# A change to a kernel

A Trainium2 kernel in Tile. Each change is traced through the code before it is run; then its result is given, and at the end why.

## The inputs

From the reference program:

~~~python
D_MODEL = 1024
BATCH = 1
SEQ = 2048
DEPTH = 1
DEC_BATCH = 1
DEC_SEQ = 64
PAST_LEN = 512
CHUNK = 64
D_MIX = D_MODEL
SSM_WIDTH = D_MIX // 2
SSM_GROUP = 16
SSM_GROUPS = SSM_WIDTH // SSM_GROUP
SSM_STATE = 64
SSM_BLOCK = 128
ATTN_WIDTH = D_MIX - SSM_WIDTH
HEAD_DIM = 64
N_HEADS = ATTN_WIDTH // HEAD_DIM
Q_BLOCK = 128
ATTN_SCALE = HEAD_DIM ** -0.5
NORM_EPS = 1e-6
IN_WIDTH = 2 * SSM_WIDTH + 4 * ATTN_WIDTH + N_HEADS
IN_SPLITS = [SSM_WIDTH, 2 * SSM_WIDTH, 2 * SSM_WIDTH + ATTN_WIDTH, 2 * SSM_WIDTH + 2 * ATTN_WIDTH,
             2 * SSM_WIDTH + 3 * ATTN_WIDTH, 2 * SSM_WIDTH + 4 * ATTN_WIDTH]
kernel_name = 'hymba_s5_fox_stream_step'
~~~

The reference program's inputs, by name, type and shape:

~~~text
x_prompt: float32 [1, 2048, 1024]
x_sample: float32 [1, 64, 1024]
cache_k: float32 [1, 1, 512, 8, 64]
cache_v: float32 [1, 1, 512, 8, 64]
cache_logf: float32 [1, 1, 512, 8]
state_ssm_re: float32 [1, 1, 32, 64]
state_ssm_im: float32 [1, 1, 32, 64]
c_prompt: float32 [1, 1024]
c_sample: float32 [1, 1024]
w_ada: float32 [1, 1024, 3072]
b_ada: float32 [1, 3072]
norm_g: float32 [1, 1024]
w_in: float32 [1, 1024, 3080]
b_f: float32 [1, 8]
q_norm_g: float32 [1, 64]
k_norm_g: float32 [1, 64]
ssm_log_dt: float32 [1, 32]
ssm_a_re: float32 [1, 32, 64]
ssm_a_im: float32 [1, 32, 64]
ssm_b_re: float32 [1, 32, 64, 16]
ssm_b_im: float32 [1, 32, 64, 16]
ssm_c_re: float32 [1, 32, 16, 64]
ssm_c_im: float32 [1, 32, 16, 64]
ssm_d: float32 [1, 32, 16]
w_glu: float32 [1, 512, 512]
b_glu: float32 [1, 512]
w_out: float32 [1, 1024, 1024]
~~~

## The kernel

This version passes the check below. Parts that the changes do not touch are left out, as marked.

~~~python
import math
from contextlib import ExitStack
from types import SimpleNamespace
import concourse.bass as bass
import concourse.tile as tile
from concourse import mybir
F32 = mybir.dt.float32
F32R = mybir.dt.float32r
BF16 = mybir.dt.bfloat16
AF = mybir.ActivationFunctionType
ALU = mybir.AluOpType
AX = mybir.AxisListType
PSUM = bass.MemoryType.PSUM
DRAM = bass.MemoryType.DRAM
P = 128
D = 1024
KT = D // P
SEQ = 2048
DEC = 64
NT = SEQ + DEC
PAST = 512
G = 32
NS = 64
PG = 16
SW = 512
H = 8
# ... lines 27 to 29 left out
NEG = -1e30
PI = math.pi
TC = 8
NCH = SEQ // TC
NCS = DEC // TC
# ... lines 35 to 42 stand in the diff
AHEAD = 2000
GATE_AT = 1
SETUP_AT = 3
LOGF_AT = 7
S5_STEPS = 3
# ... lines 48 to 55 left out
R_A1 = (110.25, 200)
R_GLU = (24, 62)
R_CST = (200, 207.75)
class Region:
    def __init__(self, nc, *segs, bufs=1):
        self.nc = nc
        self.segs = []
        self.add(segs)
        self.bufs = bufs
        self.rings = {}
    def add(self, segs):
        self.segs += [[int(1024 * a), int(1024 * b)] for a, b in segs]
    def take(self, n):
        for s in self.segs:
            if s[1] - s[0] >= n:
                s[0] += n
# ... lines 72 to 78 stand in the diff
        if key not in self.rings:
            self.ring(key, -(-n // 32) * 32, bufs or self.bufs)
        size, i, slots, made = self.rings[key]
        self.rings[key][1] += 1
        assert n <= size
        at = slots[i % len(slots)]
        if (at, n, dtype) not in made:
            made[at, n, dtype] = self.nc.alloc_sbuf_tensor_at(
                "%s_%d_%d" % (key, at, len(made)), [P, math.prod(shape[1:])], dtype, offset=SBUF + at).ap()
        return shaped(made[at, n, dtype], shape, dtype)
class Banks:
    def __init__(self, mem, *banks):
        self.banks = [mem[b] for b in banks]
    def tile(self, shape, dtype, name=None, tag=None):
        t = self.hold()
        self.free(t)
        return shaped(t[:, :math.prod(shape[1:])], shape, dtype)
    def hold(self):
        return self.banks.pop(0)
    def free(self, t):
        self.banks.append(t)
# ... lines 100 to 108 left out
def Step(tc, a, o, ctx):
    nc = tc.nc
    V, S, PL, PE = nc.vector, nc.scalar, nc.gpsimd, nc.tensor
    def pool(name, bufs=1, space=None, es=ctx, **kw):
        if space is not None:
            kw["space"] = space
        return es.enter_context(tc.tile_pool(name=name, bufs=bufs, **kw))
    def bc(ap, shape):
        return ap.to_broadcast(shape)
    def padd(out, x, y, op=ALU.add):
        PL.tensor_tensor(out, x, y, op=op)
# ... lines 120 to 125 left out
    k_p = o["k_p"][0, 0].rearrange("t h d -> t (h d)")
    v_p = o["v_p"][0, 0].rearrange("t h d -> t (h d)")
    k_s = o["k_s"][0, 0].rearrange("t h d -> t (h d)")
    v_s = o["v_s"][0, 0].rearrange("t h d -> t (h d)")
    ck = a["cache_k"][0, 0].rearrange("t h d -> t (h d)")
    cv = a["cache_v"][0, 0].rearrange("t h d -> t (h d)")
# ... lines 132 to 136 left out
    dram = pool("dram", 1, DRAM)
    u_d = dram.tile([NT, SW], F32, name="u_d")
    q_d = dram.tile([NT, SW], F32, name="q_d")
    z_d = dram.tile([D, NT], F32, name="z_d")
    ys_d = dram.tile([NT, SW], F32, name="ys_d")
    ma_d = dram.tile([SW, NT], F32, name="ma_d")
# ... lines 143 to 150 stand in the diff
    PL.affine_select(out=ident, in_=ident, compare_op=ALU.not_equal, fill=1.0, base=0,
                     pattern=[[-1, P]], channel_multiplier=1)
    identr = cst.tile([P, P], F32R, name="identr")
    V.tensor_copy(identr, ident)
    identb = cst.tile([P, P], BF16, name="identb")
    V.tensor_copy(identb, ident)
    ones = cst.tile([P, P], F32, name="ones")
    V.memset(ones, 1.0)
    triu = cst.tile([P, P], F32, name="triu")
# ... lines 160 to 177 stand in the diff
                     pattern=[[-1, P]], channel_multiplier=1)
    PL.affine_select(out=rj, in_=rj, compare_op=ALU.not_equal, fill=-1.0, base=-64,
                     pattern=[[-1, P]], channel_multiplier=1)
    kg = cst.tile([P, HD], F32, name="kg")
    qg = cst.tile([P, HD], F32, name="qg")
    bfb = cst.tile([P, H], F32, name="bfb")
    def params():
        nc.sync.dma_start(bfb, a["b_f"][0].partition_broadcast(P))
        nc.sync.dma_start(kg, a["k_norm_g"][0].partition_broadcast(P))
        nc.sync.dma_start(qg, a["q_norm_g"][0].partition_broadcast(P))
        V.tensor_scalar(qg, qg, HD ** -0.5, None, op0=ALU.mult)
    mhalf = cst.tile([P, 1], F32, name="mhalf")
    V.memset(mhalf, -0.5)
    mcol = cst.tile([P, 52], F32, name="mcol")
    gsc = cst.tile([P, KT, 2], F32, name="gsc")
    shf = cst.tile([P, KT, 2], F32, name="shf")
# ... lines 194 to 200 stand in the diff
            V.tensor_copy(hi, x)
        else:
            S.copy(hi, x)
        if el is V:
            V.tensor_tensor(lo, x, hi, op=ALU.subtract)
        else:
            padd(lo, x, hi, ALU.subtract)
# ... lines 208 to 211 left out
    def table(name):
        seen = [i for i in nc.cur_bb.bb.instructions if isinstance(i, mybir.InstActivation) and i.func in old]
# ... lines 214 to 218 left out
    def logexp(out, x, func, **kw):
        tc.add_manual_dep(S.activation(out, x, func, **kw).ins, both[0].name, nosync)
    both = []
    def mm3(ps, ah, al, bh, bl, first, last):
        PE.matmul(ps, ah, bh, start=first, stop=False)
        PE.matmul(ps, ah, bl, start=False, stop=False)
        PE.matmul(ps, al, bh, start=False, stop=last)
# ... lines 226 to 228 left out
        nc, V, S, PL, PE, a = e.nc, e.V, e.S, e.PL, e.PE, e.a
        self.e = e
        self.sb = sb = Region(e.nc, R_S5C)
        self.wp = Region(e.nc, (R_S5K[0], R_S5U[1] - 4), (18, 36), (54, 72), bufs=4)
        self.ps = Banks(e.psum, 5, 6, 7)
        rows = sb.tile([P, P], F32, name="rows")
# ... lines 235 to 242 left out
        pt = self.ps.tile([P, 512], F32, name="pt")
# ... lines 244 to 249 left out
        V.tensor_scalar(sg, th, 0.5, 0.5, op0=ALU.mult, op1=ALU.add)
# ... lines 251 to 263 left out
        nc, V, S, PL, PE = e.nc, e.V, e.S, e.PL, e.PE
        mt = self.mt
        w = self.wp.tile([P, KT, 512], F32, name="wada")
        for k2 in range(2):
# ... lines 268 to 271 left out
        pm = self.ps.tile([P, 512], F32, name="pm")
# ... lines 273 to 279 left out
            pt = self.ps.tile([P, 512], F32, name="pt")
# ... lines 281 to 286 left out
                pt = self.ps.tile([P, 512], F32, name="pt")
                PE.matmul(pt[:32], self.sel[:, s], ms, start=True, stop=True)
                gt = self.sb.tile([1, 512], F32, name="gt", bufs=2)
# ... lines 290 to 299 left out
class InProj:
# ... lines 301 to 307 left out
        self.ps = Banks(e.psum, 2, 3, 4)
# ... lines 309 to 317 left out
        nc, V, S = e.nc, e.V, e.S
        xs = []
        for t0, r, s in self.tiles(g)[i0:i0 + 2]:
# ... lines 321 to 331 left out
        nc, V, S, PL, PE = e.nc, e.V, e.S, e.PL, e.PE
        hi = self.ht.tile([P, KT, 576], F32R, tag="hi", name="hi")
        lo = self.ht.tile([P, KT, 576], F32R, tag="lo", name="lo")
        self.h[g] = (hi, lo)
        ts = self.tiles(g)
# ... lines 337 to 344 left out
                pt = self.pst.tile([P, 2, 256], F32, tag="tr", name="tr")
# ... lines 346 to 357 left out
        hi, lo = [], []
# ... lines 359 to 372 left out
    def natural(self, kind, part, gs, w=None):
        e = self.e
        nc, V, S, PL, PE = e.nc, e.V, e.S, e.PL, e.PE
        base = {"u": 0, "q": 1024, "k": 1536, "v": 2048}[kind] + 256 * part
        f = kind == "u" and part == 0
        wh, wl, n = w or self.weights([base] + ([3072] if f else []), [256] + ([8] if f else []))
        c0 = 256 * part
        for g in gs:
            hi, lo = self.h[g]
            ts = self.tiles(g)
            for i, (t0, r, s) in enumerate(ts):
                pm = self.ps.tile([P, 512], F32, tag="mm", name="mm")
# ... lines 385 to 392 left out
                else:
# ... lines 394 to 396 left out
                    S.activation(t[:r], pm[:r, :256], AF.Square)
                    V.tensor_reduce(ss[:r], tv, axis=AX.X, op=ALU.add)
                    e.rsq(ss[:r], ss[:r], HD)
                    gw = e.qg if kind == "q" else e.kg
                    V.tensor_tensor(tv, pv, e.bc(ss[:r].unsqueeze(2), [r, 4, HD]), op=ALU.mult)
                    V.tensor_tensor(tv, tv, gw[:r].unsqueeze(1).to_broadcast([r, 4, HD]), op=ALU.mult)
# ... lines 403 to 409 stand in the diff
        wh, wl, n = self.weights([base], [256])
        for g in gs:
            hi, lo = self.h[g]
            for c in range(2):
                row = 256 * part + P * c
                for t0, w in ([(0, 512)] if g < 3 else [(0, 288), (288, 288)]):
                    pm = self.ps.tile([P, 512], F32, tag="mm", name="mm")
                    for k in range(KT):
                        cs = slice(c * P, c * P + P)
                        e.mm3(pm[:, :w], wh[k][:, cs], wl[k][:, cs], hi[:, k, t0:t0 + w], lo[:, k, t0:t0 + w],
                              k == 0, k == KT - 1)
                    th = self.ev.tile([P, 512], F32, tag="th", name="th")
                    if e.both:
                        V.tensor_scalar(th[:, :w], pm[:, :w], -40.0, None, op0=ALU.max)
                        e.logexp(th[:, :w], th[:, :w], AF.Exp, scale=-1.0)
                        e.logexp(th[:, :w], th[:, :w], AF.Ln, bias=1.0)
                        e.logexp(th[:, :w], th[:, :w], AF.Exp, scale=-1.0)
                        V.scalar_tensor_tensor(th[:, :w], th[:, :w], 2.0, pm[:, :w], op0=ALU.mult, op1=ALU.mult)
                    else:
# ... lines 429 to 434 stand in the diff
        sb = self.ev
        lf = e.lf
        ab = sb.tile([P, 17, H], F32, tag="lab", name="lab", bufs=1)
        S.activation(ab, lf, AF.Abs)
        e.logexp(ab, ab, AF.Exp, scale=-1.0)
        e.logexp(ab, ab, AF.Ln, bias=1.0)
        V.scalar_tensor_tensor(lf, lf, 0.0, ab, op0=ALU.min, op1=ALU.subtract)
# ... lines 442 to 447 left out
        for src, n, c0 in ((lf, 16, 0), (cl, 5, 16)):
            w = n * H
            sv = src[:, :n].rearrange("p t h -> p (t h)")
            pc = ps.tile([P, 512], F32, name="pc")
            PE.matmul(pc[:, :w], e.triu, sv, start=True, stop=True)
            pt = ps.tile([P, 512], F32, name="pt")
            PE.matmul(pt[:, :w], e.ones, sv, start=True, stop=True)
            off = sb.tile([P, 16, H], F32, tag="off", name="off", bufs=1)
# ... lines 456 to 467 stand in the diff
        self.cp = Region(e.nc, R_S5C)
        self.kp = Region(e.nc, R_S5K, bufs=2)
        self.wk = Region(e.nc, R_S5W, bufs=2)
        self.up = Region(e.nc, R_S5U, R_X, bufs=2)
        self.ps = Banks(e.psum, 5, 6, 7)
    def setup(self):
        e = self.e
        nc, V, S, PL, PE, a = e.nc, e.V, e.S, e.PL, e.PE, e.a
        cp = self.cp
        sb = Region(e.nc, (R_S5K[0], R_S5U[1]))
        def tl(name, shape, p=sb):
            return p.tile([P] + shape, F32, name=name)
        rows = tl("prow", [4, P])
# ... lines 481 to 488 left out
        pt = self.pst.tile([P, 512], F32, tag="tr", name="tr")
# ... lines 490 to 499 left out
        def ts(out, x, s1, s2=None, op0=ALU.mult, op1=ALU.add):
# ... lines 501 to 509 left out
        S.activation(self.r8, lam, AF.Exp, scale=float(TC))
        ang = tl("ang", [G])
        tt(ang, aim, dt, ALU.mult)
        kk = tl("kk", [G])
        ts(kk, ang, 1.0 / (2 * PI))
        ts(kk, kk, 12582912.0, op0=ALU.add)
# ... lines 516 to 536 left out
        hs = tl("hs", [G])
        S.activation(hs, ang, AF.Sin, scale=0.5)
# ... lines 539 to 565 left out
        r0 = (tl("wa", [G]), tl("wb", [G]))
# ... lines 567 to 637 left out
            pt = self.pst.tile([P, 512], F32, tag="tr", name="tr")
# ... lines 639 to 650 left out
        nc, V, S, PL, PE = e.nc, e.V, e.S, e.PL, e.PE
        gs = slice(GS * s, GS * s + GS)
# ... lines 653 to 661 left out
        pt = self.pst.tile([P, 512], F32, tag="tr", name="tr")
# ... lines 663 to 672 left out
        pt = self.pst.tile([P, 512], F32, tag="tr", name="tr")
# ... lines 674 to 676 left out
        kd = wk.tile([P, 2 * TC - 1, PG], F32, tag="kd", name="kd", bufs=1)
# ... lines 678 to 695 left out
        for eng, out, x, y, op in ((V, co, bi, br, ALU.subtract), (PL, si, br, bi, ALU.add)):
            ov = out[:, :, 0:NCH].rearrange("p g (a b) -> p g a b", b=16)
            tmp = wk.tile(sh, F32, tag="tmp", name="tmp", bufs=1)
# ... lines 699 to 723 left out
        nc, V, S, PL, PE = e.nc, e.V, e.S, e.PL, e.PE
# ... lines 725 to 732 left out
            pt = self.pst.tile([P, 512], F32, tag="tr", name="tr")
# ... lines 734 to 768 left out
        V.tensor_tensor(aa, aa, bb, op=ALU.add)
# ... lines 770 to 772 left out
        nc, V, S, PL, PE = e.nc, e.V, e.S, e.PL, e.PE
# ... lines 774 to 797 left out
    def final(self):
        e = self.e
        nc, V, S, PL, PE = e.nc, e.V, e.S, e.PL, e.PE
# ... lines 801 to 804 left out
        pt = self.pst.tile([P, 512], F32, tag="tr", name="tr")
# ... lines 806 to 808 left out
        V.tensor_copy(xo[:2 * G], pt[:2 * G, :P])
        for s, n in enumerate("ps"):
            nc.sync.dma_start(e.o["re_" + n].rearrange("l b g n -> (l b g) n"), xo[G * s:G * s + G, 0:64])
            nc.sync.dma_start(e.o["im_" + n].rearrange("l b g n -> (l b g) n"), xo[G * s:G * s + G, 64:128])
# ... lines 813 to 896 stand in the diff
        if qt < 4:
            nc.sync.dma_start(qn, e.q_d[512 * qt:512 * qt + 512, c].rearrange("(t p) c -> p t c", p=P))
# ... lines 899 to 949 stand in the diff
        lead = None
        for j, (dst, lhs, rhs) in enumerate(ops):
            with ExitStack() as c:
                if lead is not None:
                    c.enter_context(e.tc.issue_after(lead.ins))
                    c.enter_context(e.tc.high_priority(offset=AHEAD))
                x = e.PE.matmul(dst, lhs, rhs, start=first and j < 2, stop=last and j >= n - 2, skip_group_check=True)
            lead = lead or x
    def attend(self, hp, qt, pieces, q):
# ... lines 959 to 1022 stand in the diff
        e.logexp(w[:, :n], pt[:, :n], AF.Ln, scale=2.0)
        e.logexp(w[:, :n], w[:, :n], AF.Exp, scale=-1.0)
# ... lines 1025 to 1036 stand in the diff
            hp, qt = order[i]
            for kd in kinds(qt):
                if (hp, kd) not in kv:
                    last = max(j for j, t in enumerate(order) if t[0] == hp and kd in kinds(t[1]))
                    kv[hp, kd] = yield from self.keys(hp, kd, last)
            first[i] = [kv[hp, kd] for kd in kinds(qt)], (yield from self.queries(hp, qt, i))
# ... lines 1043 to 1056 stand in the diff
                a = operands(i + 1) if i + 1 < len(order) else iter(())
                n = na[i + 1] if i + 1 < len(order) else 0
                d = b = 0
                for wait in guard(i):
                    yield wait
                    b += not wait
                    while not wait and d < n * b / nb[i]:
                        wait = next(a, None)
                        d += not wait
# ... lines 1066 to 1110 stand in the diff
                    count -= 1
            next(main, None)
            self.cur = i + 1
        for _ in ahead:
            pass
class Glu:
# ... lines 1117 to 1121 left out
    def steps(self):
        e = self.e
        nc, V, S, PL, PE = e.nc, e.V, e.S, e.PL, e.PE
# ... lines 1125 to 1127 left out
        for k in range(0, 4, 2):
            st = wk.tile([P, 2, SW], F32, tag="yn", name="wgs", bufs=1)
            nc.sync.dma_start(st, e.w_glu[P * k:P * k + 256].rearrange("(k p) c -> p k c", p=P))
            e.split(st, wh[:, k:k + 2], wl[:, k:k + 2])
        for t0, w in self.groups:
# ... lines 1133 to 1141 left out
                pt = self.pst.tile([P, 2, 256], F32, tag="tr", name="gtr")
# ... lines 1143 to 1153 left out
            for j in range(2):
# ... lines 1155 to 1160 left out
                for c in range(2):
                    cs = slice((2 * j + c) * P, (2 * j + c + 1) * P)
                    for k in range(4):
                        _, yh, yl = yt[k // 2]
# ... lines 1165 to 1172 left out
                e.logexp(xw, xw, AF.Exp, scale=-1.0)
                e.pmul(xw, xw, yt[j][0][:, :, :w])
                e.pmul(xw, xw, z[:, :, :w])
                nc.sync.dma_start(e.ms_d[256 * j:256 * j + 256, t0:t0 + w].rearrange("(k p) t -> p k t", p=P), xw)
                yield
class Out:
# ... lines 1179 to 1185 stand in the diff
        e = self.e
        for k in range(KT):
            for n in range(2):
                h, l = (self.mem[0].tile([P, 512], F32R, name="o%s%d%d" % (x, k, n)) for x in "hl")
                st = self.mem[0].tile([P, 512], F32, name="ost", bufs=3)
                e.nc.sync.dma_start(st, e.w_out[P * k:P * k + P, 512 * n:512 * n + 512])
# ... lines 1192 to 1194 left out
    def steps(self, tiles):
        e = self.e
        nc, V, S, PL, PE = e.nc, e.V, e.S, e.PL, e.PE
        wk = self.mem[1]
        for i in tiles:
            t0, r, s = (P * i, P, 0) if i < 16 else (SEQ, DEC, 1)
# ... lines 1201 to 1226 left out
def body(tc, a, o):
    with ExitStack() as top:
        e = Step(tc, a, o, top)
        ip = InProj(e)
        s5 = S5(e)
        ip.pst = s5.pst = Banks(e.psum, 0, 1)
# ... lines 1233 to 1241 left out
        kc = {}
        done = [0]
# ... lines 1244 to 1257 left out
        for half in ((0, 1), (2, 3)):
# ... lines 1259 to 1266 left out
            for part in range(10):
# ... lines 1268 to 1270 left out
                if not half[0] and part == SETUP_AT:
                    s5.setup()
                    kc.update({0: s5.consts(0), 1: s5.consts(1)})
                if half[0] and part == LOGF_AT:
                    while done[0] <= NSET:
                        s5_step()
# ... lines 1277 to 1291 stand in the diff
        "c_sample", "w_ada", "b_ada", "norm_g", "w_in", "b_f", "q_norm_g", "k_norm_g", "ssm_log_dt", "ssm_a_re",
        "ssm_a_im", "ssm_b_re", "ssm_b_im", "ssm_c_re", "ssm_c_im", "ssm_d", "w_glu", "b_glu", "w_out"]
_OUTS = [("y_p", (1, SEQ, D)), ("y_s", (1, DEC, D)), ("k_p", (1, 1, SEQ, H, HD)), ("v_p", (1, 1, SEQ, H, HD)),
         ("lf_p", (1, 1, SEQ, H)), ("re_p", (1, 1, G, NS)), ("im_p", (1, 1, G, NS)), ("k_s", (1, 1, DEC, H, HD)),
         ("v_s", (1, 1, DEC, H, HD)), ("lf_s", (1, 1, DEC, H)), ("re_s", (1, 1, G, NS)), ("im_s", (1, 1, G, NS))]
# ... lines 1297 to 1306 left out
    for i, (name, shape) in enumerate(_OUTS):
# ... lines 1308 to 1312 left out
~~~

## The check

Each version is built for the chip and then run in the instruction-level simulator with its race detector on. The run must end, and the outputs must be finite and agree with the reference within bounds. A version can fail by a data race, a semaphore race, a deadlock, NaN or inf, wrong values, a read of memory that it has not written, or a refusal by the build. The simulator fills memory that was never written with NaN and refuses most reads of bytes that still belong to an earlier tile. Tile gives a tile its slot at its first write; tiles of one tag take their slots in the order in which the code first writes them, while other ready work may be reordered; a deadlock over slots is found when the kernel is built.

## Change 1, to the kernel above

~~~diff
--- before.py
+++ after.py
@@ -35,8 +35,7 @@
 GS = 2
 NSET = G // GS
 SBUF = 16512
-BUFS = dict(kn=2, kx=2, qn=2, q1=1, q2=2, sa=4, s1=5, s2=4, kw=8, ks=28, vt=8, p=9)
-LEAD = 60
+LEAD = 25
 PVG = 2
 DIV = 2
 GL = 16
@@ -72,7 +71,7 @@
                 return s[0] - n
         raise ValueError("region too small for %d bytes: %s" % (n, self.segs))
     def ring(self, tag, size, bufs):
-        self.rings[tag] = [size, 0, [self.take(size) for _ in range(bufs)], {}]
+        self.rings.setdefault(tag, [size, 0, [], {}])[2].extend(self.take(size) for _ in range(bufs))
     def tile(self, shape, dtype, name=None, tag=None, bufs=None):
         n = math.prod(shape[1:]) * (2 if dtype == BF16 else 4)
         key = tag or name
@@ -143,8 +142,10 @@
     ms_d = dram.tile([SW, NT], F32, name="ms_d")
     gt_d = dram.tile([2, D], F32, name="gt_d")
     kd_d = dram.tile([NSET, 32 * GS * (2 * TC - 1), PG], F32, name="kd_d")
+    cb_d = dram.tile([H, 21 * P], F32, name="cb_d")
     cst = Region(nc, R_CST)
-    psum = [pool("bank%d" % i, 1, PSUM).tile([P, 512], F32, name="bank%d" % i) for i in range(8)]
+    twin = [pool("twin%d" % i, 1, PSUM).tile([P, 1024], F32, name="twin%d" % i) for i in range(4)]
+    psum = [twin[i // 2][:, 512 * (i % 2):512 * (i % 2) + 512] for i in range(8)]
     tmp = Region(nc, (0, 2))
     ident = cst.tile([P, P], F32, name="ident")
     PL.memset(ident, 0.0)
@@ -160,18 +161,22 @@
     PL.memset(triu, 1.0)
     PL.affine_select(out=triu, in_=triu, compare_op=ALU.is_ge, fill=0.0, base=0,
                      pattern=[[1, P]], channel_multiplier=-1)
-    mskf = tmp.tile([P, P], F32, name="mskf")
-    V.memset(mskf, 0.0)
-    PL.affine_select(out=mskf, in_=mskf, compare_op=ALU.is_ge, fill=NEG, base=0,
-                     pattern=[[-1, P]], channel_multiplier=1)
-    m_qk = cst.tile([P, P], BF16, name="m_qk")
-    V.tensor_copy(m_qk, mskf)
-    mskt = tmp.tile([P, P], F32, name="mskt")
-    V.memset(mskt, 0.0)
-    PL.affine_select(out=mskt, in_=mskt, compare_op=ALU.is_ge, fill=NEG, base=0,
-                     pattern=[[1, P]], channel_multiplier=-1)
-    m_kq = cst.tile([P, P], BF16, name="m_kq")
-    V.tensor_copy(m_kq, mskt)
+    swap = tmp.tile([P, P], F32, name="swap")
+    PL.memset(swap, 0.0)
+    for base in (64, -64):
+        PL.affine_select(out=swap, in_=swap, compare_op=ALU.not_equal, fill=1.0, base=base,
+                         pattern=[[-1, P]], channel_multiplier=1)
+    idb = [identb, cst.tile([P, P], BF16, name="identw")]
+    V.tensor_copy(idb[1], swap)
+    m_qk, m_kq = ([cst.tile([P, P], BF16, name="%s%d" % (x, i)) for i in range(2)] for x in ("m_qk", "m_kq"))
+    for sign, m in ((1, m_qk), (-1, m_kq)):
+        for base in (0, 64, -64):
+            x = tmp.tile([P, P], F32, name="msk")
+            V.memset(x, 0.0)
+            PL.affine_select(out=x, in_=x, compare_op=ALU.is_ge, fill=NEG, base=sign * base,
+                             pattern=[[-sign, P]], channel_multiplier=sign)
+            r = slice(0, 64) if base == 64 else slice(64, P) if base else slice(0, P)
+            V.tensor_copy(m[int(base != 0)][r], x[r])
     rj = cst.tile([P, P], F32, name="rj")
     PL.memset(rj, 0.0)
     PL.affine_select(out=rj, in_=rj, compare_op=ALU.not_equal, fill=1.0, base=64,
@@ -194,7 +199,7 @@
     hbg = cst.tile([P, 4], F32, name="hbg")
     lf = cst.tile([P, 17, H], F32, name="lf")
     V.memset(lf, 0.0)
-    cn = cst.tile([P, 21, H, 4], F32R, name="cn")
+    cm = cst.tile([P, H, 21], F32, name="cm")
     def split(x, hi, lo, eh=None, el=None):
         eh = eh or S
         if eh is V:
@@ -403,7 +408,7 @@
                 out_p, out_s = {"u": (e.u_d[:SEQ], e.u_d[SEQ:]), "q": (e.q_d[:SEQ], e.q_d[SEQ:]),
                                 "k": (e.k_p, e.k_s), "v": (e.v_p, e.v_s)}[kind]
                 nc.sync.dma_start(out_p[t0:t0 + r, c0:c0 + 256] if s == 0 else out_s[:, c0:c0 + 256], t[:r])
-    def gates(self, part, gs):
+    def gates(self, part, gs, between=None):
         e = self.e
         nc, V, S, PL, PE = e.nc, e.V, e.S, e.PL, e.PE
         base = (512 if part < 2 else 2560) + 256 * (part % 2)
@@ -429,6 +434,8 @@
                         S.activation(th[:, :w], pm[:, :w], AF.Tanh, scale=0.5)
                         V.scalar_tensor_tensor(th[:, :w], th[:, :w], 1.0, pm[:, :w], op0=ALU.add, op1=ALU.mult)
                     nc.sync.dma_start(e.z_d[row:row + P, 512 * g + t0:512 * g + t0 + w], th[:, :w])
+                    if between:
+                        between()
     def logf(self, ps):
         e = self.e
         nc, V, S, PL, PE = e.nc, e.V, e.S, e.PL, e.PE
@@ -456,12 +463,8 @@
             V.memset(off[:, 0], 0.0)
             for t in range(1, n):
                 V.tensor_tensor(off[:, t], off[:, t - 1], pt[:, (t - 1) * H:t * H], op=ALU.add)
-            cm = sb.tile([P, 16, H], F32, tag="lab", name="cm", bufs=1)
-            V.scalar_tensor_tensor(cm[:, :n], off[:, :n], -1.0, pc[:, :w].rearrange("p (t h) -> p t h", h=H),
-                                   op0=ALU.mult, op1=ALU.subtract)
-            V.tensor_copy(e.cn[:, c0:c0 + n, :, 0], e.bc(e.ones[:, 0:1].unsqueeze(2), [P, n, H]))
-            V.tensor_copy(e.cn[:, c0:c0 + n, :, 1], cm[:, :n])
-            V.tensor_tensor(e.cn[:, c0:c0 + n, :, 2], cm[:, :n], e.cn[:, c0:c0 + n, :, 1], op=ALU.subtract)
+            V.scalar_tensor_tensor(e.cm.rearrange("p h t -> p t h")[:, c0:c0 + n], off[:, :n], -1.0,
+                                   pc[:, :w].rearrange("p (t h) -> p t h", h=H), op0=ALU.mult, op1=ALU.subtract)
 class S5:
     def __init__(self, e):
         self.e = e
@@ -813,84 +816,116 @@
 class Attn:
     def __init__(self, e):
         self.e = e
-        self.mem = Region(e.nc, R_A1, (R_GLU[1], R_A1[0]), (0, R_GLU[0]), bufs=2)
-        for tag, kb in (("kn", 2), ("kx", 4.125), ("qn", 2), ("q1", 4.125), ("q2", 2.125), ("sa", 2), ("s1", 2),
-                        ("s2", 2), ("kw", 0.25), ("ks", 2), ("vt", 2)):
-            self.mem.ring(tag, int(1024 * kb), BUFS[tag])
-        self.taken, self.until, self.cur = {}, {}, 0
-        self.pst, self.pst_, self.po = (Banks(e.psum, *b) for b in ((5, 6, 0, 7, 1), (2, 3), (4,)))
-        V = e.V
-        qc = self.mem.tile([P, 4], F32, name="qc", bufs=1)
-        V.memset(qc, 1.0)
-        V.memset(qc[:, 0:1], 0.0)
-        self.qc = self.mem.tile([P, 4], F32R, name="qcr", bufs=1)
-        V.tensor_copy(self.qc, qc)
-    def claim(self, pool, shape, tag, bufs, last, dtype=F32R):
+        self.mem = mem = Region(e.nc, R_A1, (R_GLU[1], R_A1[0]), (0, R_GLU[0]), bufs=2)
+        mem.ring("kn", 2048, 2)
+        mem.ring("qn", 2048, 2)
+        self.kb = mem.tile([P, 20 * P + DEC], F32R, name="kb", bufs=1)
+        self.mq = [mem.tile([P, 4, 73], F32R, name="mq%d" % hp, bufs=1) for hp in range(4)]
+        for tag, kb, n in (("qs", 2, 6), ("sm", 2, 3), ("pb", 1, 2), ("kw", 0.25, 4), ("vn", 0.5, 2), ("cw", 0.5, 2),
+                           ("pm", 0.125, 2), ("cb", 4, 3), ("vt", 2, 3), ("ks", 2, 11), ("cb", 4, 3), ("vt", 2, 4),
+                           ("ks", 2, 7),
+                           ("p", 4, 5), ("acc", 4, 2)):
+            mem.ring(tag, int(1024 * kb), n)
+        self.taken, self.until, self.cur, self.seen = {}, {}, 0, 0
+        self.given = []
+        self.early = True
+        self.pst, self.po = (Banks(e.psum, *b) for b in ((4, 5, 6), (7,)))
+        self.st = 0
+    def bias(self):
+        e = self.e
+        nc, V, S, PE = e.nc, e.V, e.S, e.PE
+        zero = self.mem.tile([P, 512], F32, tag="kn", name="zero")
+        V.memset(zero, 0.0)
+        one = self.mem.tile([P, 8], F32, tag="cw", name="one")
+        V.memset(one, 1.0)
+        at = self.mem.rings["ks"][2]
+        tmp = Region(e.nc, (at[0] / 1024, at[0] / 1024 + 20))
+        cx = tmp.tile([P, 21, P], F32R, name="cx")
+        for t in range(0, 21, 4):
+            n = min(4, 21 - t)
+            V.tensor_copy(cx[:, t:t + n], zero.rearrange("p (t c) -> p t c", c=P)[:, :n])
+        ct = tmp.tile([P, 2, P], F32, name="ct")
+        cf = e.cm.rearrange("p h t -> p (h t)")
+        pt = self.pst.tile([P, 512], F32, tag="tr", name="tr")
+        PE.transpose(pt[:, :P], cf[:, :P], e.ident)
+        PE.transpose(pt[:21 * H - P, P:2 * P], cf[:, P:], e.ident)
+        V.tensor_copy(ct[:, 0], pt[:, :P])
+        V.tensor_copy(ct[:21 * H - P, 1], pt[:21 * H - P, P:2 * P])
+        rows = e.cb_d.rearrange("h (t p) -> (h t) p", p=P)
+        nc.sync.dma_start(rows[:P], ct[:, 0])
+        nc.sync.dma_start(rows[P:], ct[:21 * H - P, 1])
+        for h in range(2):
+            V.tensor_copy(cx[:, :, 64 * h], e.bc(one[:, 0:1], [P, 21]))
+            c = e.cm.rearrange("p (a b) t -> p t a b", b=2)[:, :, :, h]
+            hi, lo = (cx[:, :, 64 * h + 1:64 * h + 9].rearrange("p t (a b) -> p t a b", b=2)[:, :, :, i] for i in range(2))
+            V.tensor_copy(hi, c)
+            V.tensor_tensor(lo, c, hi, op=ALU.subtract)
+        for t in range(0, 21, 4):
+            n = min(4, 21 - t)
+            pt = self.pst.tile([P, 512], F32R, tag="tr", name="trr")
+            for i in range(n):
+                PE.transpose(pt[:, i * P:i * P + P], cx[:, t + i], e.identr)
+            w = min(512, 20 * P + DEC - t * P)
+            S.copy(self.kb[:, t * P:t * P + w], pt[:, :w])
+        for hp, m in enumerate(self.mq):
+            V.tensor_copy(m, zero[:, :292].rearrange("p (t c) -> p t c", t=4))
+            for h in range(2):
+                V.tensor_copy(m[:, :, 64 * h + 2 * hp + 1:64 * h + 2 * hp + 3], one.rearrange("p (t c) -> p t c", t=4))
+        for _ in range(3):
+            V.tensor_copy(self.mem.tile([P, 512], F32R, tag="sm", name="sm"), zero)
+    def claim(self, shape, tag, last, dtype=F32R):
+        at = self.mem.rings[tag][2]
+        bufs = len(at)
         n = self.taken.get(tag, 0)
-        while self.until.get((tag, n % bufs), -1) >= self.cur:
+        while (self.until.get((tag, n % bufs), -1) >= (self.seen if tag[0] == "c" else self.cur)
+               or self.early and at[self.mem.rings[tag][1] % bufs] < 1024 * R_A1[0]):
             yield True
         self.taken[tag] = n + 1
         self.until[tag, n % bufs] = last
-        return pool.tile(shape, dtype, name=tag, bufs=bufs)
+        return self.mem.tile(shape, dtype, tag=tag, name=tag)
     def slots(self, tag):
         n, _, at, _ = self.mem.rings[tag]
         return [(o / 1024, (o + n) / 1024) for o in at]
-    def unused(self, tag, per):
-        at = self.slots(tag)
-        used = {(3 * per + i) % len(at) for i in range(per)}
-        return [x for i, x in enumerate(at) if i not in used]
-    def tp(self, src, rows, cols, nt, dst, eng):
-        e = self.e
-        pt = self.pst.tile([P, 512], F32R, tag="tr", name="trr")
+    def spare(self, *tags):
+        new = [x for tag in tags for i, x in enumerate(self.slots(tag))
+               if self.until[tag, i] < (self.seen if tag[0] == "c" else self.cur) and x not in self.given]
+        self.given += new
+        return new
+    def turned(self, x, nt, rows, hi, lo):
+        e = self.e
+        pt = self.pst.tile([P, 512], F32, tag="tr", name="tr")
         for t in range(nt):
-            e.PE.transpose(pt[:cols, t * P:t * P + rows], src(t), e.identr[:rows, :rows])
+            e.PE.transpose(pt[:, t * P:t * P + rows], x[:rows, t], e.ident[:rows, :rows])
         w = (nt - 1) * P + rows
-        if eng is e.S:
-            e.S.copy(dst[:cols, :w], pt[:cols, :w])
-        else:
-            e.V.tensor_copy(dst[:cols, :w], pt[:cols, :w])
+        e.S.copy(hi[:, :w], pt[:, :w])
+        e.V.tensor_tensor(lo[:, :w], pt[:, :w], hi[:, :w], op=ALU.subtract)
     def keys(self, hp, kind, last):
         e = self.e
         nc, V, S, PL = e.nc, e.V, e.S, e.PL
         c = slice(hp * P, hp * P + P)
-        nt, rows = (1, DEC) if kind == "n" else (4, P)
+        new = kind == "n"
+        nt, rows = (1, DEC) if new else (4, P)
+        w = nt * rows
+        t0 = 20 if new else 16 if kind == "c" else 4 * kind
         kn = self.mem.tile([P, 4, P], F32, tag="kn", name="kn")
-        if kind == "n":
-            vt = yield from self.claim(self.mem, [P, 1, P], "vn", 2, last, F32)
-        else:
-            vt = yield from self.claim(self.mem, [P, 4, P], "vt", BUFS["vt"], last, F32)
-        if kind == "n":
+        vt = yield from self.claim([P, nt, P], "vn" if new else "vt", last, F32)
+        if new:
             nc.sync.dma_start(kn[:rows, 0], e.k_s[:, c])
             nc.sync.dma_start(vt[:rows, 0], e.v_s[:, c])
-            t0 = 20
         else:
-            kd, vd, t0 = (e.ck, e.cv, 16) if kind == "c" else (e.k_p, e.v_p, 4 * kind)
-            r0 = 0 if kind == "c" else 512 * kind
+            kd, vd, r0 = (e.ck, e.cv, 0) if kind == "c" else (e.k_p, e.v_p, 512 * kind)
             nc.sync.dma_start(kn, kd[r0:r0 + 512, c].rearrange("(t p) c -> p t c", p=P))
             nc.sync.dma_start(vt, vd[r0:r0 + 512, c].rearrange("(t p) c -> p t c", p=P))
-        kx = self.mem.tile([P, 4, 2, 132], F32R, tag="kx", name="kx")
-        kv = kn[:rows, :nt].rearrange("p t (h d) -> p t h d", h=2)
-        V.tensor_copy(kx[:rows, :nt, :, 64:128], kv)
-        e.padd(kx[:rows, :nt, :, 0:64], kv, kx[:rows, :nt, :, 64:128], ALU.subtract)
-        V.tensor_copy(kx[:rows, :nt, :, 128:131], e.cn[:rows, t0:t0 + nt, 2 * hp:2 * hp + 2, 0:3])
-        res = []
-        for h in range(2):
-            kk = []
-            for _ in range(2):
-                if kind == "n":
-                    kk.append((yield from self.claim(self.mem, [P, 64], "kw", BUFS["kw"], last)))
-                else:
-                    kk.append((yield from self.claim(self.mem, [P, 512], "ks", BUFS["ks"], last)))
-            k1, k2 = kk
-            self.tp(lambda t: kx[:rows, t, h, 0:128], rows, P, nt, k1, S)
-            yield
-            self.tp(lambda t: kx[:rows, t, h, 64:131], rows, 67, nt, k2, S)
-            yield
-            res.append((k1, k2))
-        return res, vt, nt, rows, kind
+        cb = yield from self.claim([P, 2, w], "cw" if new else "cb", last, F32)
+        nc.sync.dma_start(cb, e.cb_d[2 * hp:2 * hp + 2, t0 * P:t0 * P + w].partition_broadcast(P))
+        hi = yield from self.claim([P, w], "kw" if new else "ks", last)
+        lo = yield from self.claim([P, w], "kw" if new else "ks", last)
+        self.turned(kn, nt, rows, hi, lo)
+        yield
+        return hi, lo, vt, cb, self.kb[:, t0 * P:], nt, rows, kind
     def queries(self, hp, qt, i):
         e = self.e
-        nc, V, S, PL, PE = e.nc, e.V, e.S, e.PL, e.PE
+        nc = e.nc
         c = slice(hp * P, hp * P + P)
         nt = 4 if qt < 4 else 1
         qn = self.mem.tile([P, 4, P], F32, tag="qn", name="qn")
@@ -899,51 +934,42 @@
         else:
             nc.sync.dma_start(qn[:64, 0], e.q_d[SEQ:NT, c])
             nc.sync.dma_start(qn[64:128, 0], e.q_d[SEQ:NT, c])
-        q1 = self.mem.tile([P, 4, 2, 132], F32R, tag="q1", name="q1", bufs=1)
-        q2 = self.mem.tile([P, 4, 2, 68], F32R, tag="q2", name="q2")
-        qv = qn[:, :nt].rearrange("p t (h d) -> p t h d", h=2)
-        V.tensor_copy(q1[:, :nt, :, 0:64], qv)
-        V.tensor_copy(q1[:, :nt, :, 64:128], qv)
-        V.tensor_copy(q1[:, :nt, :, 128:131], self.qc[:, 0:3].unsqueeze(1).unsqueeze(1).to_broadcast([P, nt, 2, 3]))
-        e.padd(q2[:, :nt, :, 0:64], qv, q1[:, :nt, :, 0:64], ALU.subtract)
-        V.tensor_copy(q2[:, :nt, :, 65:67], self.qc[:, 1:3].unsqueeze(1).unsqueeze(1).to_broadcast([P, nt, 2, 2]))
-        out = []
-        for h in range(2):
-            s1 = yield from self.claim(self.mem, [P, 512], "s1", BUFS["s1"], i)
-            sa = self.mem.tile([P, 512], F32R, tag="sa", name="sa", bufs=4)
-            self.tp(lambda t: q1[:, t, h, 0:128], P, P, nt, s1, S)
-            yield
-            self.tp(lambda t: q1[:, t, h, 64:131], P, 67, nt, sa, S)
-            yield
-            out.append((s1, sa))
-        return out, q2
+        hi = yield from self.claim([P, 512], "qs", i)
+        lo = yield from self.claim([P, 512], "qs", i)
+        self.turned(qn, nt, P, hi, lo)
+        yield
+        return hi, lo
     def maxima(self, hp, qt, i, pieces, q):
         e = self.e
         nc, V, S, PL, PE = e.nc, e.V, e.S, e.PL, e.PE
         nt = 4 if qt < 4 else 1
-        q1, q2 = q
         pm = self.mem.tile([P, 4, 2, 4], F32, tag="pm", name="pm")
-        out = []
+        for t in range(nt):
+            ts = slice(t * P, t * P + P)
+            for pi, (kh, kl, vt, cb, kb, kt, rows, kind) in enumerate(pieces):
+                n = (t + 1) * P if kind == qt else (kt - 1) * P + rows
+                ps = [self.pst.tile([P, 512], F32, tag="ap", name="ap") for _ in range(2)]
+                ops = [(ps[h][:, :n], q[0][64 * h:64 * h + 64, ts], kh[64 * h:64 * h + 64, :n]) for h in range(2)]
+                if kind == qt or kind == "n":
+                    w = min(n, rows)
+                    ops += [(ps[h][:, n - w:n], e.idb[m][64 * h:64 * h + 64], e.m_qk[m][64 * h:64 * h + 64, :w])
+                            for m in range(2) for h in range(2)]
+                self.pairs(ops, True, True)
+                for h in range(2):
+                    b = self.mem.tile([P, 512], BF16, tag="pb", name="pb")
+                    V.tensor_tensor_reduce(b[:, :n], ps[h][:, :n], cb[:, h, :n], 1.0, NEG, ALU.add, ALU.max,
+                                           accum_out=pm[:, t, h, pi:pi + 1])
+                yield
+        m = self.mq[hp]
         for h in range(2):
-            s1, sa = q1[h]
-            for t in range(nt):
-                for pi, (ks, vt, kt, rows, kind) in enumerate(pieces):
-                    diag = kind == qt or kind == "n"
-                    n = (t + 1) * P if kind == qt else (kt - 1) * P + rows
-                    ps = self.pst.tile([P, 512], F32, tag="ap", name="ap")
-                    PE.matmul(ps[:, :n], sa[:67, t * P:t * P + P], ks[h][1][:67, :n], start=True, stop=not diag)
-                    if diag:
-                        w = min(n, P) if kind == qt else rows
-                        PE.matmul(ps[:, n - w:n], e.identb, e.m_qk[:, :w], start=False, stop=True)
-                    V.tensor_reduce(pm[:, t, h, pi:pi + 1], ps[:, :n], axis=AX.X, op=ALU.max)
-                    yield
-        V.tensor_reduce(q2[:, :nt, :, 64], pm[:, :nt, :, :len(pieces)], axis=AX.X, op=ALU.max, negate=True)
-        for h in range(2):
-            s2 = yield from self.claim(self.mem, [P, 512], "s2", BUFS["s2"], i)
-            self.tp(lambda t: q2[:, t, h, 0:67], P, 67, nt, s2, S)
-            yield
-            out.append((q1[h][0], s2))
-        return out
+            V.tensor_reduce(m[:, :nt, 64 * h], pm[:, :nt, h, :len(pieces)], axis=AX.X, op=ALU.max, negate=True)
+        sm = yield from self.claim([P, 512], "sm", i)
+        pt = self.pst.tile([P, 512], F32R, tag="tr", name="trr")
+        for t in range(nt):
+            PE.transpose(pt[:73, t * P:t * P + P], m[:, t], e.identr)
+        S.copy(sm[:73, :nt * P], pt[:73, :nt * P])
+        yield
+        return q[0], q[1], sm
     def pairs(self, ops, first, last):
         e = self.e
         n = len(ops)
@@ -959,64 +985,63 @@
         e = self.e
         nc, V, S, PL, PE = e.nc, e.V, e.S, e.PL, e.PE
         nq = 512 if qt < 4 else P
+        qh, ql, sm = q
         po = self.po.tile([P, 512], F32, tag="o", name="o")
         z = self.mem.tile([P, 512], F32, tag="z", name="z")
         nz = nq if qt < 4 else DEC
         nc.sync.dma_start(z[:, :nz], e.z_d[512 + P * hp:640 + P * hp, 512 * qt:512 * qt + nz])
-        blocks = []
-        for ks, vt, kt, rows, kind in pieces:
-            for t in range(kt):
-                blocks.append((ks, vt, t, rows, kind))
+        blocks = [(piece, t) for piece in pieces for t in range(piece[5])]
         nb = len(blocks)
-        acc = [[None, None], [None, None]]
+        acc = [None, None]
         sums = []
         group, opened = [], False
-        for i, (ks, vt, t, rows, kind) in enumerate(blocks):
+        for i, ((kh, kl, vt, cb, kb, kt, rows, kind), t) in enumerate(blocks):
             diag = kind == qt or kind == "n"
             c0 = t * P if kind == qt else 0
             n = nq - c0
             kc = slice(t * P, t * P + rows)
-            ptl = []
-            for h in range(2):
-                ps = self.pst_.tile([P, 512], F32, tag="st", name="st")
-                PE.matmul(ps[:rows, :n], ks[h][0][:, kc], q[h][0][:, c0:nq], start=True, stop=False)
-                PE.matmul(ps[:rows, :n], ks[h][1][:67, kc], q[h][1][:67, c0:nq], start=False, stop=not diag)
-                if diag:
-                    PE.matmul(ps[:rows, :P], e.identb[:rows, :rows], e.m_kq[:rows], start=False, stop=True)
-                p = self.mem.tile([P, 512], F32, tag="p", name="p", bufs=BUFS["p"])
-                e.logexp(p[:rows, :n], ps[:rows, :n], AF.Exp)
-                ptl.append(p)
-                whole = not c0 and rows == P
-                j = 0 if not whole or i % DIV == 0 or (i == nb - 1 and acc[h][1] is None) else 1
-                if i == 0:
-                    acc[h][0] = p
-                elif j == 1 and acc[h][1] is None:
-                    acc[h][1] = p
+            ps = self.twin()
+            ops = []
+            for a, b in ((kb, sm), (kh, qh), (kl, qh), (kh, ql)):
+                for h in range(2):
+                    hs = slice(64 * h, 64 * h + 64)
+                    ops.append((ps[:rows, h, :n], a[hs, kc], b[hs, c0:nq]))
+            if diag:
+                ops += [(ps[:rows, h, :P], e.idb[m][64 * h:64 * h + 64, :rows], e.m_kq[m][64 * h:64 * h + 64])
+                        for m in range(2) for h in range(2)]
+            self.pairs(ops, True, True)
+            p = self.mem.tile([P, 2, 512], F32, tag="p", name="p")
+            e.logexp(p[:rows, :, :n], ps[:rows, :, :n], AF.Exp)
+            whole = not c0 and rows == P
+            j = 0 if not whole or i % DIV == 0 or (i == nb - 1 and acc[1] is None) else 1
+            if i == 0:
+                acc[0] = p
+            elif j == 1 and acc[1] is None:
+                acc[1] = p
+            else:
+                x = acc[j]
+                if i < 5 and not any(x is y for y in sums):
+                    y = self.mem.tile([P, 2, 512], F32, tag="acc", name="acc")
+                    sums.append(y)
+                    if not whole:
+                        V.tensor_copy(y[:, :, :nq], x[:, :, :nq])
+                        x = y
+                    acc[j] = y
                 else:
-                    x = acc[h][j]
-                    if i < 5 and not any(x is y for y in sums):
-                        y = self.mem.tile([P, 512], F32, name="acc%d" % j)
-                        sums.append(y)
-                        if not whole:
-                            V.tensor_copy(y[:, :nq], x[:, :nq])
-                            x = y
-                        acc[h][j] = y
-                    else:
-                        y = x
-                    (V if j == 0 else PL).tensor_tensor(y[:rows, c0:nq], x[:rows, c0:nq], p[:rows, :n], op=ALU.add)
-            group.append((i, vt, t, rows, c0, n, ptl))
+                    y = x
+                (V if j == 0 else PL).tensor_tensor(y[:rows, :, c0:nq], x[:rows, :, c0:nq], p[:rows, :, :n], op=ALU.add)
+            group.append((vt, t, rows, c0, n, p))
             if len(group) == PVG or i == nb - 1:
-                order = group if not qt and group[0][0] == 0 else group[::-1]
-                self.pairs([(po[64 * h:64 * h + 64, gc:nq], gv[:gr, gt, 64 * h:64 * h + 64], gp[h][:gr, :gn])
-                            for gi, gv, gt, gr, gc, gn, gp in order for h in (1, 0)], not opened, i == nb - 1)
+                order = group if not qt and i < PVG else group[::-1]
+                self.pairs([(po[64 * h:64 * h + 64, gc:nq], gv[:gr, gt, 64 * h:64 * h + 64], gp[:gr, h, :gn])
+                            for gv, gt, gr, gc, gn, gp in order for h in (1, 0)], not opened, i == nb - 1)
                 opened = True
                 group = []
             yield
-        pt = self.pst_.tile([P, 512], F32, tag="st", name="sum")
-        for h in range(2):
-            if acc[h][1] is not None:
-                PL.tensor_tensor(acc[h][0][:, :nq], acc[h][0][:, :nq], acc[h][1][:, :nq], op=ALU.add)
-        self.pairs([(pt[64 * h:64 * h + 64, :nq], e.ones[:, :64], acc[h][0][:, :nq]) for h in (1, 0)], True, True)
+        pt = self.twin()[:, 0]
+        if acc[1] is not None:
+            PL.tensor_tensor(acc[0][:, :, :nq], acc[0][:, :, :nq], acc[1][:, :, :nq], op=ALU.add)
+        self.pairs([(pt[64 * h:64 * h + 64, :nq], e.ones[:, :64], acc[0][:, h, :nq]) for h in (1, 0)], True, True)
         n = nq if qt < 4 else DEC
         cols = slice(512 * qt, 512 * qt + n)
         w = self.mem.tile([P, 512], F32, tag="w", name="w")
@@ -1025,12 +1050,16 @@
         V.tensor_tensor(z[:, :n], po[:, :n], z[:, :n], op=ALU.mult)
         e.pmul(w[:, :n], w[:, :n], z[:, :n])
         nc.sync.dma_start(e.ma_d[P * hp:P * hp + P, cols], w[:, :n])
-    def run(self, glu, out):
-        order = []
+    def twin(self):
+        self.st ^= 1
+        return self.e.twin[self.st].rearrange("p (h q) -> p h q", h=2)
+    def start(self):
+        self.order = order = []
         for hp in range(4):
             qts = [4, 0, 1, 2, 3]
             order += [(hp, qt) for qt in (qts if hp % 2 == 0 else qts[:1] + qts[:0:-1])]
-        kv, ready, first = {}, {}, {}
+        kv, first = {}, {}
+        self.ready = ready = {}
         def kinds(qt):
             return ["c", "n"] if qt == 4 else list(range(qt + 1))
         def operands(i):
@@ -1043,14 +1072,15 @@
         def guard(i):
             pieces, q = first[i]
             ready[i] = pieces, (yield from self.maxima(*order[i], i, pieces, q))
+            self.seen = i + 1
         na, nb, seen = [], [], set()
         for hp, qt in order:
             new = [kd for kd in kinds(qt) if (hp, kd) not in seen]
             seen.update((hp, kd) for kd in new)
-            na.append(4 * len(new) + 4)
-            nb.append((8 * (qt + 1) if qt < 4 else 4) + 2)
-        total = [4 * qt + 4 if qt < 4 else 5 for _, qt in order]
-        steps = sum(na) + sum(nb)
+            na.append(len(new) + 1)
+            nb.append((4 * (qt + 1) if qt < 4 else 2) + 1)
+        self.total = [4 * qt + 4 if qt < 4 else 5 for _, qt in order]
+        self.steps = sum(na) + sum(nb)
         def preps():
             yield from operands(0)
             for i in range(len(order)):
@@ -1066,45 +1096,44 @@
                         if not wait:
                             yield
                 yield from a
-        gen = preps()
-        done = blk = count = 0
-        def advance(n):
-            nonlocal done
-            while done < n:
-                if next(gen, None):
-                    break
-                done += 1
+        self.gen = preps()
+        self.done = 0
+    def advance(self, n):
+        while self.done < n:
+            if next(self.gen, None):
+                break
+            self.done += 1
+    def run(self, glu, out):
+        order, total = self.order, self.total
+        blk = count = 0
+        self.early = False
         glu.pst = self.pst
         ahead = glu.steps()
         over = False
         per = glu.nsteps / (sum(total[:GL]) - 8)
         for i, (hp, qt) in enumerate(order):
-            while i not in ready:
-                assert not next(gen, None)
-                done += 1
+            while i not in self.ready:
+                assert not next(self.gen, None)
+                self.done += 1
             if i == GL:
                 for _ in ahead:
                     pass
-                out.mem[0].add([R_GLU] + self.unused("ks", 20) + self.unused("vt", 5))
+                out.mem[0].add([R_GLU] + self.spare("ks", "vt", "cb") + self.slots("kn"))
                 ahead = out.weights()
                 per = 1
                 count = 0
-            if i == GL:
-                out.mem[0].add(self.slots("kn") + self.slots("kx"))
-            if i >= 18 and not over and next(gen, "end") == "end":
+            if i >= 18 and not over and next(self.gen, "end") == "end":
                 for _ in ahead:
                     pass
-                last = [self.mem.rings["ks"][2][(self.taken["ks"] - n) % BUFS["ks"]] for n in range(8, 0, -1)]
-                out.mem[1].add(self.slots("qn") + self.slots("q1") + self.slots("q2") + self.slots("sa")
-                          + [(o / 1024, o / 1024 + 2) for o in last])
+                out.mem[1].add(self.slots("qn") + self.spare("ks", "vt", "cb", "qs", "sm"))
                 ahead = out.steps(range(15, 11, -1))
                 per = 1
                 over = True
-            main = self.attend(hp, qt, *ready[i])
+            main = self.attend(hp, qt, *self.ready[i])
             for b in range(total[i]):
                 next(main)
                 blk += 1
-                advance(LEAD + (steps - LEAD) * blk / sum(total))
+                self.advance(LEAD + (self.steps - LEAD) * blk / sum(total))
                 count += per
                 while count >= 1:
                     next(ahead, None)
@@ -1179,7 +1208,7 @@
     def __init__(self, e):
         self.e = e
         self.mem = [Region(e.nc), Region(e.nc)]
-        self.ps = Banks(e.psum, 5, 6, 0, 7, 1)
+        self.ps = Banks(e.psum, 4, 5, 6)
         self.oh = {}
         self.gate = {}
     def weights(self):
@@ -1277,15 +1306,20 @@
                     s5.final()
                     e.both.append(e.table("natural_log_exp_and_others"))
                     ip.logf(s5.ps)
+                    at = Attn(e)
+                    at.bias()
+                    at.start()
                 if part < 6:
                     ip.natural("kvq"[part // 2], part % 2, half)
                 else:
-                    ip.gates(part - 6, half)
+                    ip.gates(part - 6, half, (lambda: at.advance(at.done + 2)) if half[0] and part > LOGF_AT else None)
                 if half[0]:
                     for _ in range(S5_STEPS):
                         s5_step()
         out = Out(e)
-        Attn(e).run(Glu(e), out)
+        at.run(Glu(e), out)
+        for b in (0, 1, 2, 3, 7):
+            out.ps.free(e.psum[b])
         for _ in out.steps([16] + list(range(11, -1, -1))):
             pass
 _INS = ["x_prompt", "x_sample", "cache_k", "cache_v", "cache_logf", "state_ssm_re", "state_ssm_im", "c_prompt",
~~~

### Trace

1. The diff in order:
 - `BUFS` goes and `LEAD` becomes 25.
 - `ring` can extend an existing tag.
 - `cb_d` is new in DRAM.
 - The eight banks become halves of four `twin` tiles.
 - Masks become pairs `m_qk[0..1]`, `m_kq[0..1]` with `idb`.
 - `cn` becomes `cm [P,H,21]`.
 - `gates` takes a `between` hook.
 - `logf` writes `cm`.
 - `Attn` has new rings, `bias`, `claim`, `spare`, `turned`, `keys`, `queries`, `maxima` and `attend` with both heads side by side.
 - `run` is split into `start`, `advance` and `run`.
 - `Out.ps` becomes banks 4, 5, 6.
 - `body` builds `Attn` at `LOGF_AT`.

2. Space in `R_A1` = 89.75 KiB. The sum is kn 4, qn 4, kb 10.25, mq 4 x 1184 bytes = 4.625, qs 12, sm 6, pb 2, kw 1, vn 1, cw 1, pm 0.25, cb 12, vt 6, ks 22. That is 86.125, leaving 3.625. The next cb (4096 bytes) goes to segment (62, 110.25): 12. One vt fits the 3.625, three go on: 18. ks 7: 32. p takes four there: 48 of 48.25. The fifth p goes to (0, 24), acc brings it to 12, then z and w (two each) to 20 of 24. It fits. In `cst`, cn's 2688 bytes leave while 672 + 256 + 512 arrive, so it shrinks.

3. Masks. For `base=64`, sign 1, the kept condition is p + 64 - c >= 0, copied to rows 0-63. For -64 it is p - 64 - c >= 0, copied to rows 64-127. So `m_qk[1]` row r holds mask row r ± 64, and `swap` sends row r to output r ± 64. With h=0, m=0 gives outputs 0-63 and m=1 gives 64-127, a full mask from K=64. For rows=64 and h=1, `idb[0][64:128,:64]` is zero and `idb[1][64:128,:64]` is the identity on mask rows 0-63. Correct. `msk` has one slot, but its reuse is of one tensor in program order, which Tile tracks.

4. Bias rows. `cf` column is h*21+t; transposes give 128 + 40 rows, matching `(h t) p` of `cb_d` (168 rows). `cx` column 64h is one, and 64h+1+2a+i is hi/lo of head 2a+h. `mq[hp]` has -max at 64h and ones at 64h+2hp+1, +2, so a=hp is selected. The highest column is 64+8=72, inside 73. Are sm rows 73-127 unwritten when `b[hs]` reads 64:128? The three copies of `zero` in `bias` fill all three sm slots first; that closes it. kb's last copy has w=64 of 2624 columns.

5. Ring offsets. `bias` takes one cw slot and three sm slots without `claim`. sm: 3 mod 3 = 0, so `until` and slots agree, which `spare("sm")` needs. cw is shifted by one, but cw is never given to `spare`, and its period of 2 still pairs claim n with n-2. `cx` and `ct` use 11.5 KiB of ks's contiguous 22 KiB and are read out within `bias`.

6. Row tiles and PSUM. The Trainium skill (PSUM page) says different row tiles may not access one bank at once. In `maxima`, `ps[0]` and `ps[1]` are successive banks of 4, 5, 6; every op of h goes to `ps[h]`. In `attend`, `ps[:, h]` is one bank of a twin, h=0 with rows 0-63 and h=1 with rows 64-127. Masks keep h too. `start=first and j < 2` gives each score bank exactly one clear, on its first op. Closed.

7. `e.logexp(p[:rows, :, :n], ps[:rows, :, :n])` reads across two banks. The skill's errata page says a single instruction may read multiple PSUM banks on TRN2. `tensor_tensor_reduce` has one PSUM input and one SBUF input, cb, so the one-PSUM-input rule holds; accum_out is F32. The argument order of that builder call cannot be confirmed from the printed lines.

8. Scores: kb·sm + kh·qh + kl·qh + kh·ql. The maximum uses only hi·hi plus cb, but the same value is subtracted in numerator and sum, so its error cancels.

9. Sums. For qt=0: i=0 `acc[0]=p`; i=1 is not whole, so it is copied to y and added from column 128. For qt=3: i=1 sets `acc[1]`, i=2 and 3 make y in the two acc slots, and i=4 is in place. For qt=4: i=4 has 64 rows and adds into y[:64]. The PV order for qt=0 opens with the full-width block since i=1 < PVG.

10. Could a forced step meet `assert not next(self.gen, None)`? Each head pair takes five pieces: ks has 9 places, vt 7, cb 6. Piece p waits on p-9, p-7 or p-6, all in earlier head pairs whose last use precedes the current `cur` (or `seen`, i after guard(i-1), for cb). qs and sm look three steps back. No wait occurs when forced. In the early phase a slot below 110.25 KiB makes `claim` yield True; `run` sets `early=False` first.

11. Early reads. k, v and q are written in parts 0-5 of both halves before part 7, and `between` starts after `LOGF_AT`, so program order puts those writes first. Bank 4 is shared by `ip.ps` and `at.pst`: `between()` stands after `th` has consumed `pm`, so nothing live is overwritten. S5 has been drained by `while done[0] <= NSET`. The region of InProj's buffers is in left-out lines.

12. Handing over at i=16: ready[16] (hp 3, qt 3) needed all hp 3 pieces, so no ks, vt, cb or kn claim remains. Free are ks 10 (20 KiB), vt 3 (6), cb 3 (12), kn 4 and R_GLU 38: 80 KiB against 16 x 4 + 6 = 70. All 18, 7 and 6 `until` keys exist by then.

13. At the second hand-over, step counts are 232 in all; at i=18 the target is about 218 and guard(19) remains, so the generator normally ends at i=19. Then 23 pieces of 2 KiB are free, against about 18 before. Out's own need is in left-out lines. `out.ps` on 4, 5, 6 starts only after preps end, while attend uses 0-3 and 7.

14. Weighing. No fault was found. The riskiest new access is sm rows 73-127 read by the K=64 matmul at h=1, closed by `V.tensor_copy(self.mem.tile([P, 512], F32R, tag="sm", name="sm"), zero)`. What remains open is the hidden memory layout and Glu's or Out's use of only three banks. The forecast is a pass.

Verdict before the run: it passes the check (chance of passing: 77 in 100).

### Result

The version passed the check. It also gave the right result on a Trainium2 chip.

## Why change 1 passed

A near version failed with a data race:

~~~text
PsumBankConflict: PSUM bank conflict (core 0): PE WRITE(twin2_77) and the earlier PE WRITE(twin2_77) both use PSUM bank 5, partitions 0-31, and nothing orders them: the earlier instruction is PE instruction #4654 and engine PE is only synchronized with PE instructions through #4626. PSUM collision: two Tensor Engine matmuls from different row tiles (stationary operands at SBUF partitions 0 and 64, tiling mode 64x128) write the same PSUM bank quadrant (partitions 0-127 and 0-127) without ordering. The PE array runs different row tiles of one tiling mode concurrently; on trn2 this is NRT error 1004 (PSUM_COLLISION) at 4 or more fp32 columns per matmul and silently wrong sums at 1-2 columns.
[cut]
~~~

From that version to this one (the hunks that bear on the fault; 3 others are left out):

~~~diff
--- before.py
+++ after.py
@@ -162,16 +162,20 @@
     PL.affine_select(out=triu, in_=triu, compare_op=ALU.is_ge, fill=0.0, base=0,
                      pattern=[[1, P]], channel_multiplier=-1)
-    mskf = tmp.tile([P, P], F32, name="mskf")
-    V.memset(mskf, 0.0)
-    PL.affine_select(out=mskf, in_=mskf, compare_op=ALU.is_ge, fill=NEG, base=0,
-                     pattern=[[-1, P]], channel_multiplier=1)
-    m_qk = cst.tile([P, P], BF16, name="m_qk")
-    V.tensor_copy(m_qk, mskf)
-    mskt = tmp.tile([P, P], F32, name="mskt")
-    V.memset(mskt, 0.0)
-    PL.affine_select(out=mskt, in_=mskt, compare_op=ALU.is_ge, fill=NEG, base=0,
-                     pattern=[[1, P]], channel_multiplier=-1)
-    m_kq = cst.tile([P, P], BF16, name="m_kq")
-    V.tensor_copy(m_kq, mskt)
+    swap = tmp.tile([P, P], F32, name="swap")
+    PL.memset(swap, 0.0)
+    for base in (64, -64):
+        PL.affine_select(out=swap, in_=swap, compare_op=ALU.not_equal, fill=1.0, base=base,
+                         pattern=[[-1, P]], channel_multiplier=1)
+    idb = [identb, cst.tile([P, P], BF16, name="identw")]
+    V.tensor_copy(idb[1], swap)
+    m_qk, m_kq = ([cst.tile([P, P], BF16, name="%s%d" % (x, i)) for i in range(2)] for x in ("m_qk", "m_kq"))
+    for sign, m in ((1, m_qk), (-1, m_kq)):
+        for base in (0, 64, -64):
+            x = tmp.tile([P, P], F32, name="msk")
+            V.memset(x, 0.0)
+            PL.affine_select(out=x, in_=x, compare_op=ALU.is_ge, fill=NEG, base=sign * base,
+                             pattern=[[-sign, P]], channel_multiplier=sign)
+            r = slice(0, 64) if base == 64 else slice(64, P) if base else slice(0, P)
+            V.tensor_copy(m[int(base != 0)][r], x[r])
     rj = cst.tile([P, P], F32, name="rj")
     PL.memset(rj, 0.0)
@@ -945,5 +953,5 @@
                 if kind == qt or kind == "n":
                     w = min(n, rows)
-                    ops += [(ps[h ^ m][:, n - w:n], e.identb[64 * h:64 * h + 64], e.m_qk[64 * h:64 * h + 64, :w])
+                    ops += [(ps[h][:, n - w:n], e.idb[m][64 * h:64 * h + 64], e.m_qk[m][64 * h:64 * h + 64, :w])
                             for m in range(2) for h in range(2)]
                 self.pairs(ops, True, True)
@@ -1000,5 +1008,5 @@
                     ops.append((ps[:rows, h, :n], a[hs, kc], b[hs, c0:nq]))
             if diag:
-                ops += [(ps[:rows, h ^ m, :P], e.identb[64 * h:64 * h + 64, :rows], e.m_kq[64 * h:64 * h + 64])
+                ops += [(ps[:rows, h, :P], e.idb[m][64 * h:64 * h + 64, :rows], e.m_kq[m][64 * h:64 * h + 64])
                         for m in range(2) for h in range(2)]
             self.pairs(ops, True, True)
~~~

The easiest place to break was the causal mask. A stationary operand of 64 partitions from `identb` supplies only half of the 128 output rows, so each head needs two mask matmuls per bank.

The near version took the other half from the other head's partitions: `ps[h ^ m][:, n - w:n], e.identb[64 * h:64 * h + 64]`. At m=1 that sends row tile 64 into the bank that head 0's scores fill, and row tile 0 into head 1's. The message reports such a collision: two PE writes to bank 5 with stationary operands at partitions 0 and 64, unordered. It does not name the source lines. They are likely those in `maxima`, since bank 5 lies in twin2, which `self.pst` uses, while `attend` takes its score banks from twins 0 and 1. The near version has the same crossing in `attend`; the printed message does not show whether it was reached.

This version writes `ps[h]` for both m, with `e.idb[m]` and `e.m_qk[m]`. `swap` sends row r to output r ± 64, and `m_qk[1]` and `m_kq[1]` hold the mask rows shifted by 64, so both halves come from the head's own row tile. Each bank then sees one row tile per group.

The rule is on the Trainium skill's PSUM page and, more narrowly, in the message: different row tiles of one tiling mode may not write the same PSUM bank quadrant without ordering, and software must keep them apart.

The trace in hindsight. Step 6, with step 3, decided it: every op of h goes to `ps[h]`, and the shifted masks make that give the full mask. Those reasons match what the near version's run shows.

Step 8 is false in "uses only hi·hi plus cb": on pieces with `kind == qt or kind == "n"`, `maxima` also adds the two `e.idb[m]`, `e.m_qk[m]` matmuls. The conclusion there does not depend on it. The space sums, the 232 steps, the 80 against 70 KiB and the 23 against 18 pieces all recount as stated.

The pass settles step 7's doubt about the argument order of `tensor_tensor_reduce`, and, for this run, step 11's hidden buffer region and step 13's unseen need of `Out`. Those two rested on left-out lines.

To carry over. When two heads are packed into row tiles at partitions 0 and 64, check for every matmul, mask matmuls included, that the stationary operand's start partition matches the row tile of the other matmuls of its tiling mode that write the same PSUM bank quadrant without ordering; if half the rows must come from elsewhere, look for a shifted copy on the same partitions.
